# Software-pipelining the low-part split in the PLE up-projection loop of `embed` on the vector engine

A Trainium2 kernel in raw Bass, reviewed for correctness before it was run.

## The reference

~~~python
import math
import jax, jax.numpy as jnp
from jax import lax
import numpy as np
D_MODEL = 1024
BATCH = 1
SEQ = 1024
DEPTH = 2
EPS = 1e-6
PLE_DIM = 256
D_FF = 4 * D_MODEL
N_EVEN = (DEPTH + 1) // 2
N_ODD = DEPTH // 2
S5_WIDTH = D_MODEL // 2
S5_GROUP = 16
S5_GROUPS = S5_WIDTH // S5_GROUP
S5_STATE = 64
HG_WIDTH = D_MODEL // 2
HG_HEADS = 4
HG_DK = HG_WIDTH // HG_HEADS
HG_DV = HG_WIDTH // HG_HEADS
HG_CHUNK = 64
EVEN_IN = S5_WIDTH + 4 * HG_WIDTH
N_Q_HEADS = 16
N_KV_HEADS = 4
HEAD_DIM = D_MODEL // N_Q_HEADS
Q_PER_KV = N_Q_HEADS // N_KV_HEADS
WINDOW = 128
ATT_BLOCK = WINDOW
ODD_IN = (N_Q_HEADS + 2 * N_KV_HEADS) * HEAD_DIM
kernel_name = "hybrid_s5_hgrn2_swa_sink_trunk"
def rms_norm(x, g):
    xf = x.astype(jnp.float32)
    y = xf * lax.rsqrt(jnp.mean(xf * xf, axis=-1, keepdims=True) + EPS)
    return (y * g.astype(jnp.float32)).astype(x.dtype)
def s5_mixer(u, lam_re, lam_im, log_dt, b_re, b_im, c_re, c_im, d_skip, w_glu, b_glu):
    f32 = jnp.float32
    bsz, L, _ = u.shape
    uf = u.astype(f32).reshape(bsz, L, S5_GROUPS, S5_GROUP)
    lr = jnp.minimum(lam_re.astype(f32), -1e-4)
    li = lam_im.astype(f32)
    dt = jnp.exp(log_dt.astype(f32))[:, None]
    mag = jnp.exp(lr * dt)
    ar = mag * jnp.cos(li * dt)
    ai = mag * jnp.sin(li * dt)
    den = lr * lr + li * li
    xr = ar - 1.0
    zr = (xr * lr + ai * li) / den
    zi = (ai * lr - xr * li) / den
    br = b_re.astype(f32)
    bi = b_im.astype(f32)
    bbar_re = zr[..., None] * br - zi[..., None] * bi
    bbar_im = zr[..., None] * bi + zi[..., None] * br
    bu_re = jnp.einsum('blgh,gph->blgp', uf, bbar_re)
    bu_im = jnp.einsum('blgh,gph->blgp', uf, bbar_im)
    a_re = jnp.broadcast_to(ar, bu_re.shape)
    a_im = jnp.broadcast_to(ai, bu_im.shape)
    def combine(e1, e2):
        ar1, ai1, br1, bi1 = e1
        ar2, ai2, br2, bi2 = e2
        return (ar2 * ar1 - ai2 * ai1,
                ar2 * ai1 + ai2 * ar1,
                ar2 * br1 - ai2 * bi1 + br2,
                ar2 * bi1 + ai2 * br1 + bi2)
    _, _, s_re, s_im = lax.associative_scan(combine, (a_re, a_im, bu_re, bu_im), axis=1)
    y = (jnp.einsum('blgp,ghp->blgh', s_re, c_re.astype(f32))
         - jnp.einsum('blgp,ghp->blgh', s_im, c_im.astype(f32))
         + d_skip.astype(f32) * uf)
    z = jax.nn.gelu(y.reshape(bsz, L, S5_WIDTH))
    out = z * jax.nn.sigmoid(z @ w_glu.astype(f32) + b_glu.astype(f32))
    return out.astype(u.dtype)
def hgrn2_mixer(q, f_logit, inp, g, lb, head_norm):
    f32 = jnp.float32
    bsz, L, _ = q.shape
    nc = L // HG_CHUNK
    lbf = lb.astype(f32)
    zf = f_logit.astype(f32)
    log_f = jnp.logaddexp(jnp.log(jnp.maximum(lbf, 1e-30)),
                          jnp.log1p(-lbf) + jax.nn.log_sigmoid(zf))
    k = (1.0 - lbf) * jax.nn.sigmoid(-zf)
    def to_chunks(t, d):
        return t.astype(f32).reshape(bsz, nc, HG_CHUNK, HG_HEADS, d).transpose(1, 0, 3, 2, 4)
    qc = to_chunks(q, HG_DK)
    kc = to_chunks(k, HG_DK)
    vc = to_chunks(inp, HG_DV)
    gc = to_chunks(log_f, HG_DK)
    causal = jnp.tril(jnp.ones((HG_CHUNK, HG_CHUNK), dtype=bool))
    def step(S, xs):
        q_c, k_c, v_c, g_c = xs
        b = jnp.cumsum(g_c, axis=2)
        o_inter = jnp.einsum('bhtk,bhkv->bhtv', q_c * jnp.exp(b), S)
        diff = b[:, :, :, None, :] - b[:, :, None, :, :]
        decay = jnp.exp(jnp.where(causal[None, None, :, :, None], diff, -jnp.inf))
        att = jnp.einsum('bhtk,bhtsk,bhsk->bhts', q_c, decay, k_c)
        o = o_inter + jnp.einsum('bhts,bhsv->bhtv', att, v_c)
        b_last = b[:, :, -1:, :]
        S_new = (jnp.exp(b_last[:, :, 0, :])[..., None] * S
                 + jnp.einsum('bhsk,bhsv->bhkv', k_c * jnp.exp(b_last - b), v_c))
        return S_new, o
    S0 = jnp.zeros((bsz, HG_HEADS, HG_DK, HG_DV), f32)
    _, o = lax.scan(step, S0, (qc, kc, vc, gc))
    o = o.transpose(1, 0, 3, 2, 4).reshape(bsz, L, HG_HEADS, HG_DV)
    o = o * lax.rsqrt(jnp.mean(o * o, axis=-1, keepdims=True) + EPS) * head_norm.astype(f32)
    o = o.reshape(bsz, L, HG_WIDTH) * jax.nn.silu(g.astype(f32))
    return o.astype(q.dtype)
def swa_sink_attention(q, k, v, sinks):
    f32 = jnp.float32
    bsz, L = q.shape[0], q.shape[1]
    nb = L // ATT_BLOCK
    qb = q.reshape(bsz, nb, ATT_BLOCK, N_KV_HEADS, Q_PER_KV, HEAD_DIM)
    def window_blocks(t):
        tp = jnp.pad(t, ((0, 0), (ATT_BLOCK, 0), (0, 0), (0, 0)))
        tb = tp.reshape(bsz, nb + 1, ATT_BLOCK, N_KV_HEADS, HEAD_DIM)
        return jnp.concatenate([tb[:, :-1], tb[:, 1:]], axis=2)
    kw = window_blocks(k)
    vw = window_blocks(v)
    scale = 1.0 / math.sqrt(HEAD_DIM)
    scores = jnp.einsum('bntkgd,bnskd->bnkgts', qb, kw).astype(f32) * scale
    t_loc = jnp.arange(ATT_BLOCK)[:, None] + ATT_BLOCK
    s_loc = jnp.arange(2 * ATT_BLOCK)[None, :]
    dist = t_loc - s_loc
    valid = (dist >= 0) & (dist < WINDOW)
    key_pos = jnp.arange(nb)[:, None] * ATT_BLOCK + jnp.arange(2 * ATT_BLOCK)[None, :] - ATT_BLOCK
    valid = valid[None, :, :] & (key_pos >= 0)[:, None, :]
    slopes = jnp.exp2(-8.0 * jnp.arange(1, N_Q_HEADS + 1, dtype=f32) / N_Q_HEADS)
    slopes = slopes.reshape(N_KV_HEADS, Q_PER_KV)
    scores = scores - slopes[:, :, None, None] * dist.astype(f32)
    scores = jnp.where(valid[None, :, None, None, :, :], scores, -jnp.inf)
    sink = sinks.astype(f32).reshape(N_KV_HEADS, Q_PER_KV)[None, None, :, :, None, None]
    m = jnp.maximum(jnp.max(scores, axis=-1, keepdims=True), sink)
    pr = jnp.exp(scores - m)
    pr = pr / (jnp.sum(pr, axis=-1, keepdims=True) + jnp.exp(sink - m))
    out = jnp.einsum('bnkgts,bnskd->bntkgd', pr.astype(v.dtype), vw)
    return out.reshape(bsz, L, N_Q_HEADS * HEAD_DIM)
def setup_inputs(seed: int = 0) -> dict:
    key = jax.random.key(seed)
    ks = jax.random.split(key, 32)
    f32 = jnp.float32
    def nrm(k, shape, scale):
        return jax.random.normal(k, shape, f32) * scale
    def gain(k, shape):
        return 1.0 + 0.02 * jax.random.normal(k, shape, f32)
    lam_im0 = jnp.pi * jnp.arange(S5_STATE, dtype=f32)
    return {
        "x": jax.random.normal(ks[0], (BATCH, SEQ, D_MODEL), f32),
        "p": jax.random.normal(ks[1], (DEPTH, BATCH, SEQ, PLE_DIM), f32),
        "mix_norm": gain(ks[2], (DEPTH, D_MODEL)),
        "mlp_norm": gain(ks[3], (DEPTH, D_MODEL)),
        "ple_norm": gain(ks[4], (DEPTH, D_MODEL)),
        "final_norm": gain(ks[5], (D_MODEL,)),
        "w_in_even": nrm(ks[6], (N_EVEN, D_MODEL, EVEN_IN), D_MODEL ** -0.5),
        "w_out_even": nrm(ks[7], (N_EVEN, S5_WIDTH + HG_WIDTH, D_MODEL), (S5_WIDTH + HG_WIDTH) ** -0.5),
        "s5_lam_re": -0.5 + 0.01 * jax.random.normal(ks[8], (N_EVEN, S5_GROUPS, S5_STATE), f32),
        "s5_lam_im": lam_im0 + 0.01 * jax.random.normal(ks[9], (N_EVEN, S5_GROUPS, S5_STATE), f32),
        "s5_log_dt": jax.random.uniform(ks[10], (N_EVEN, S5_GROUPS), f32,
                                        minval=math.log(1e-3), maxval=math.log(1e-1)),
        "s5_b_re": nrm(ks[11], (N_EVEN, S5_GROUPS, S5_STATE, S5_GROUP), (2 * S5_GROUP) ** -0.5),
        "s5_b_im": nrm(ks[12], (N_EVEN, S5_GROUPS, S5_STATE, S5_GROUP), (2 * S5_GROUP) ** -0.5),
        "s5_c_re": nrm(ks[13], (N_EVEN, S5_GROUPS, S5_GROUP, S5_STATE), S5_STATE ** -0.5),
        "s5_c_im": nrm(ks[14], (N_EVEN, S5_GROUPS, S5_GROUP, S5_STATE), S5_STATE ** -0.5),
        "s5_d": nrm(ks[15], (N_EVEN, S5_GROUPS, S5_GROUP), 1.0),
        "s5_w_glu": nrm(ks[16], (N_EVEN, S5_WIDTH, S5_WIDTH), S5_WIDTH ** -0.5),
        "s5_b_glu": nrm(ks[17], (N_EVEN, S5_WIDTH), 0.01),
        "hgrn_lb_logits": nrm(ks[18], (N_EVEN, HG_WIDTH), 1.0),
        "hgrn_norm": gain(ks[19], (N_EVEN, HG_HEADS, HG_DV)),
        "w_qkv_odd": nrm(ks[20], (N_ODD, D_MODEL, ODD_IN), D_MODEL ** -0.5),
        "w_o_odd": nrm(ks[21], (N_ODD, N_Q_HEADS * HEAD_DIM, D_MODEL), (N_Q_HEADS * HEAD_DIM) ** -0.5),
        "attn_sinks": nrm(ks[22], (N_ODD, N_Q_HEADS), 0.5),
        "w_mlp_in": nrm(ks[23], (DEPTH, D_MODEL, D_FF), D_MODEL ** -0.5),
        "w_mlp_out": nrm(ks[24], (DEPTH, D_FF, D_MODEL), D_FF ** -0.5),
        "w_ple_up": nrm(ks[25], (DEPTH, PLE_DIM, D_MODEL), PLE_DIM ** -0.5),
        "w_ple_gate": nrm(ks[26], (DEPTH, D_MODEL, D_MODEL), D_MODEL ** -0.5),
    }
def reference(x, p, mix_norm, mlp_norm, ple_norm, final_norm, w_in_even, w_out_even,
              s5_lam_re, s5_lam_im, s5_log_dt, s5_b_re, s5_b_im, s5_c_re, s5_c_im, s5_d,
              s5_w_glu, s5_b_glu, hgrn_lb_logits, hgrn_norm, w_qkv_odd, w_o_odd, attn_sinks,
              w_mlp_in, w_mlp_out, w_ple_up, w_ple_gate):
    bsz, L, _ = x.shape
    lb_sm = jax.nn.softmax(hgrn_lb_logits.astype(jnp.float32), axis=0)
    lower_bounds = jnp.cumsum(lb_sm, axis=0) - lb_sm[0:1]
    h = x
    for i in range(DEPTH):
        j = i // 2
        hn = rms_norm(h, mix_norm[i])
        if i % 2 == 0:
            proj = hn @ w_in_even[j]
            u, q_b, f_b, i_b, g_b = jnp.split(
                proj, [S5_WIDTH, S5_WIDTH + HG_WIDTH, S5_WIDTH + 2 * HG_WIDTH,
                       S5_WIDTH + 3 * HG_WIDTH], axis=-1)
            y_a = s5_mixer(u, s5_lam_re[j], s5_lam_im[j], s5_log_dt[j], s5_b_re[j], s5_b_im[j],
                           s5_c_re[j], s5_c_im[j], s5_d[j], s5_w_glu[j], s5_b_glu[j])
            y_b = hgrn2_mixer(q_b, f_b, i_b, g_b, lower_bounds[j], hgrn_norm[j])
            h = h + jnp.concatenate([y_a, y_b], axis=-1) @ w_out_even[j]
        else:
            proj = hn @ w_qkv_odd[j]
            nq = N_Q_HEADS * HEAD_DIM
            nkv = N_KV_HEADS * HEAD_DIM
            q = proj[..., :nq].reshape(bsz, L, N_Q_HEADS, HEAD_DIM)
            k = proj[..., nq:nq + nkv].reshape(bsz, L, N_KV_HEADS, HEAD_DIM)
            v = proj[..., nq + nkv:].reshape(bsz, L, N_KV_HEADS, HEAD_DIM)
            h = h + swa_sink_attention(q, k, v, attn_sinks[j]) @ w_o_odd[j]
        hn = rms_norm(h, mlp_norm[i])
        h = h + jnp.square(jax.nn.relu(hn @ w_mlp_in[i])) @ w_mlp_out[i]
        hn = rms_norm(h, ple_norm[i])
        h = h + (p[i] @ w_ple_up[i]) * jax.nn.sigmoid(hn @ w_ple_gate[i])
    return rms_norm(h, final_norm)
_drawn_inputs = setup_inputs
def setup_inputs(seed=0):
    import zlib
    import numpy as np
    out = dict(_drawn_inputs(seed))
    spreads = {}
    factors = {'mlp_norm': 2.781,
     'ple_norm': 64.0,
     'final_norm': 7.346,
     's5_lam_re': 64.0,
     's5_lam_im': 23.16,
     's5_log_dt': 24.032,
     's5_b_re': 32.536,
     's5_b_im': 32.552,
     's5_c_re': 32.472,
     's5_c_im': 32.624,
     's5_b_glu': 64.0,
     'hgrn_norm': 7.271,
     'attn_sinks': 16.102}
    for name, (base, spread) in spreads.items():
        noise = np.random.default_rng([zlib.crc32(name.encode()), seed]).standard_normal(out[name].shape)
        drawn = base * np.exp(spread * noise) if base else spread * noise
        out[name] = __import__('jax').numpy.asarray(drawn.astype(out[name].dtype))
    for name, factor in factors.items():
        out[name] = (out[name] * factor).astype(out[name].dtype)
    return out
~~~

## The kernel before

This version passed the check below.

Parts that the change does not touch are left out, as marked.

~~~python
from contextlib import ExitStack, contextmanager
import numpy as np
import concourse.bass as bass
from concourse import mybir
F32, F32R = mybir.dt.float32, mybir.dt.float32r
ALU, ACT = mybir.AluOpType, mybir.ActivationFunctionType
X = mybir.AxisListType.X
P = 128
D, T, FF, PLE = 1024, 1024, 4096, 256
KT = D // P
NB = T // P
HALF = 512
EPS = 1e-6
S5W, GRP, STATES = 512, 16, 64
GROUPS, PAIRS = 32, 16
L = 8
CH = T // L
HEADS = 4
LEVELS = 7
SUB = 32
STEPS = 2 * LEVELS
QH, KVH, HD = 16, 4, 64
BLOCKS = 2 * NB
STEPS_AT = 2 * BLOCKS
LAG = 2
V_STEP = 12
RING = 4
FAR = 1.0e32
CREDIT = 1
TWO_PI = 6.283185307179586
GELU = float(np.sqrt(2.0 / np.pi))
MAGIC = 12582912.0
SLAB = dict(u=0, heads=4, glu=20, out=22, mlp0=30, gate0=94, up0=102, qkv=104, wo=116, mlp1=124, gate1=188, up1=196)
UNIT = dict(u=0, heads=4, glu=20, out=24, mlp0=32, gate0=96, up0=104, qkv=112, wo=118, mlp1=126, gate1=190, up1=198)
ROW = dict(mix=0, mlp=16, ple=32, final=48, head_norm=56, b_glu=60, lb=64, lam_re=68, lam_im=84)
N_ROWS = 100
# ... lines 37 to 52 left out
def build(nc, a, out):
# ... lines 54 to 57 left out
    K = 1024
    H_AT, XAH_AT, XAL_AT, XBH_AT, XBL_AT = (base + i * 32 * K for i in range(5))
    RAW_AT = base + 160 * K
    W_AT = RAW_AT + 8 * K
    MISC_AT = W_AT + 16 * K
    H = at("residual", [P, KT, T], F32, H_AT)
    XAh, XAl = at("x_hi", [P, KT, T], F32R, XAH_AT), at("x_lo", [P, KT, T], F32R, XAL_AT)
    XBh, XBl = at("mid_hi", [P, KT, T], F32R, XBH_AT), at("mid_lo", [P, KT, T], F32R, XBL_AT)
    RAW = at("w_raw", [P, 2, KT * P], F32, RAW_AT)
    WH, WL = at("w_hi", [P, 2, KT * P], F32R, W_AT), at("w_lo", [P, 2, KT * P], F32R, W_AT + 8 * K)
    RSTD = at("rstd", [P, T], F32, MISC_AT)
    ST = [at(f"stage{i}", [P, T], F32, MISC_AT + (1 + i) * 4 * K) for i in range(4)]
    SUMSQ, SQ = ST[3], ST[2]
# ... lines 71 to 78 left out
    COLS = small("vectors", [P, N_ROWS])
# ... lines 80 to 88 left out
    def col(name, i):
        return COLS[:, ROW[name] + i:ROW[name] + i + 1]
    U = at("s5_u", [P, GROUPS, CH], F32, H_AT)
    TOEP = at("s5_toeplitz", [P, GROUPS, P], F32, H_AT + 16 * K)
    EW = at("s5_end_weights", [P, PAIRS, 2, P], F32, XBH_AT)
    YS = at("s5_y_chunks", [P, GROUPS, CH], F32, XBH_AT)
    BA = at("s5_ba", [P, 2, PAIRS, L, GRP], F32, XBH_AT + 16 * K)
    GK = at("s5_kernel", [GRP, GROUPS, P], F32, XBH_AT + 16 * K)
    CR = at("s5_state", [P, 2, PAIRS, CH], F32, XBH_AT + 16 * K)
    ROT = at("s5_rotation", [P, 2, PAIRS, CH], F32, XBL_AT)
    CA = at("s5_ca", [P, 2, PAIRS, L, GRP], F32, XBL_AT + 16 * K)
    CROW = at("s5_c_rows", [P, 2, 2, P], F32, XBL_AT)
    BRAW = at("s5_b", [P, 2, PAIRS, GRP], F32, XBL_AT + 2 * K)
    BB = at("s5_bbar", [P, 2, PAIRS, GRP], F32, MISC_AT + 16 * K)
    C0 = at("s5_c", [P, 2, PAIRS, GRP], F32, MISC_AT + 18 * K)
    PW = at("s5_powers", [P, 2, PAIRS, L + 1], F32, XBL_AT + 8 * K)
    PR = at("s5_params", [P, 28, PAIRS], F32, XBL_AT + 10 * K)
    PT1 = at("s5_tmp", [P, 1024], F32, XBL_AT + 12 * K)
    PT2 = at("s5_wide_tmp", [P, PAIRS, L, GRP], F32, XBH_AT)
    YT = at("s5_y", [P, 4, T], F32, XBL_AT)
    XS = at("x_tokens", [P, KT, NB, P], F32, XBH_AT)
    ROWS = at("vector_rows", [N_ROWS, P], F32, XBL_AT + 12 * K)
    hg = XAH_AT
    FR = at("hg_f", [P, 2, 2, HALF], F32, hg)
    QR = at("hg_q", [P, 2, 2, HALF], F32, hg + 8 * K)
    VR = at("hg_v", [P, 2, 2, HALF], F32, hg + 16 * K)
    KQ = at("hg_queries_keys", [P, 2, 2, 2, HALF], F32, hg + 24 * K)
    TT = at("hg_block_decay", [P, 2, T], F32, hg + 40 * K)
    G = at("hg_g", [P, T], F32, hg + 48 * K)
    PC = at("hg_gate", [P, 2, T], F32, hg + 52 * K)
    TMP = at("hg_sigmoid", [P, 2, HALF], F32, hg + 60 * K)
    SS = at("hg_state", [P, 2, 4, P], F32, H_AT)
    PA = at("hg_squares", [P, 2, HALF], F32, H_AT + 4 * K)
    PD = at("hg_rstd", [P, 2, HALF], F32, H_AT + 8 * K)
    YB = at("hg_product", [P, 2, HALF], F32, H_AT + 12 * K)
    VT = at("hg_v_tokens", [P, 2, HALF], F32, H_AT + 16 * K)
    KDT = at("hg_k_tokens", [P, 2, HALF], F32, H_AT + 20 * K)
    AT = at("hg_att", [P, 2, HALF], F32, H_AT + 24 * K)
    ATD = at("hg_att_near", [P, 2, 4, SUB], F32, H_AT + 28 * K)
    NEAR = at("hg_near_masks", [P, 4, SUB], F32, H_AT + 29 * K)
    SAME = at("hg_same_block", [P, P], F32, H_AT + 29 * K + 512)
    FULL = at("hg_full_masks", [P, 5, P], F32, MISC_AT + 12 * K)
    SCX = at("at_scores_x", [P, RING, 4, 2 * P], F32, XBH_AT + 16 * K)
    SCA = at("at_scores_a", [P, RING, 4, 2 * P], F32, XAH_AT)
    VTX = at("at_v_tokens_x", [P, NB, P], F32, XBL_AT + 16 * K)
    BIASX = at("at_bias_x", [P, 4, 2 * P], F32, XBL_AT + 24 * K)
    PTX = at("at_probs_t_x", [P, 2, 4, P], F32, XBL_AT + 28 * K)
    PTA = at("at_probs_t_a", [P, 2, 4, P], F32, XAH_AT + 16 * K)
    BIASA = at("at_bias_a", [P, 4, 2 * P], F32, XAH_AT + 20 * K)
    PART = at("wo_part", [P, KT, T], F32, XAL_AT)
# ... lines 139 to 147 left out
    PIN = at("p_tokens", [P, NB, PLE], F32, XBH_AT + 16 * K)
    GATE = at("gate", [P, KT, T], F32, XBL_AT)
    OT = at("out_tokens", [P, NB, D], F32, XAH_AT)
    HG = at("residual_gain", [P, KT, T], F32, XAL_AT)
    def dram(name, shape):
        return nc.dram_tensor(name, shape, F32, kind="Internal").ap()
# ... lines 154 to 158 left out
    with ctx:
        PS = ctx.enter_context(nc.psum_tensor("ps", [P, 8, HALF], F32))
        ACC = [PS[:, 0:2, :], PS[:, 2:4, :]]
        def flat(ap):
            return ap.rearrange("p a b -> p (a b)")
        def sem(name):
            return ctx.enter_context(nc.semaphore(name))
# ... lines 166 to 178 left out
        S = {n: sem(n) for n in names}
# ... lines 180 to 192 left out
        def _(sp):
# ... lines 194 to 219 left out
            def rows(name, n, src):
                sp.dma_start(ROWS[ROW[name]:ROW[name] + n, :], src).then_inc(S["rows_loaded"], 16)
            sp.dma_start(ROWS[0:16, :], a["mix_norm"].rearrange("i (k p) -> (i k) p", p=P)).then_inc(S["gains_loaded"], 16)
            for k in range(KT):
# ... lines 224 to 493 left out
        def _(pe):
# ... lines 495 to 516 left out
            XA, XB = (XAh, XAl), (XBh, XBl)
# ... lines 518 to 673 left out
            NEARS, DIRECT, OB, XB_ = (4, 5), (6, 7), (0, 1), (2, 3)
# ... lines 675 to 984 left out
        def _(act):
# ... lines 986 to 991 left out
            def settle():
                act.nop().then_inc(S["act_passed"], 1)
            def finish(norm, gain, g0):
                with act.Fori(0, KT) as m:
                    hm = H[:, bass.ds(m, 1), :].rearrange("p a t -> p (a t)")
                    wait("h_ready", m + (8 * norm + 1))
                    fn(XAh[:, bass.ds(m, 1), :].rearrange("p a t -> p (a t)"), hm, ACT.Identity,
                       scale=COLS[:, bass.ds(m + (ROW[gain] + g0), 1)]).then_inc(S["x_hi_done"], 1)
                    wait("sq_used", m + 8 * norm + CREDIT)
                    fn(SQ[:, :], hm, ACT.Square).then_inc(S["sq_done"], 1)
# ... lines 1002 to 1192 left out
            def hidden(u, m):
# ... lines 1194 to 1196 left out
                fn(XBh[:, bass.ds(m, 1), :].rearrange("p a t -> p (a t)"), ST[1][:, :], ACT.Copy).then_inc(S["mid_hi_done"], 1)
            def mlp(name, norm_after, gain, g0):
                f0 = free_of(UNIT[name])[1]
                start = own.n
# ... lines 1201 to 1204 left out
                own.n = start + 32
                finish(norm_after, gain, g0)
            def embed(i, norm, nroot, after):
                u0 = UNIT[f"gate{i}"]
                act.wait_ge(S["acc_done"], u0)
                act.dma_start(PIN[:, :, :], a["p"][i, 0].rearrange("(t p) e -> p t e", p=P)).then_inc(S["p_loaded"], 16)
                root(nroot)
                for m in range(KT):
                    act.wait_ge(S["acc_free"], free_of(u0)[1] + m)
                    fn(GATE[:, m, :], ST[m % 2][:, :], ACT.Sigmoid).then_inc(S["gate_done"], 1)
                    if m in (2, 3):
                        k = m - 2
                        act.wait_ge(S["p_tr"], 2 * i + k + 1)
                        fn(PTh[:, k, :], flat(PS[:, 4 + 2 * k:6 + 2 * k, :]), ACT.Copy).then_inc(S["p_hi"], 1)
                if after:
                    finish(*after)
            mlp("mlp0", 2, "ple", 0)
            embed(0, 2, 1, (3, "mix", 8))
# ... lines 1223 to 1290 left out
        def _(dve):
# ... lines 1292 to 1297 left out
            def add_squares(norm, m):
                dve.wait_ge(S["sq_done"], m + (8 * norm + 1))
                tt(SUMSQ[:, :], SUMSQ[:, :], SQ[:, :], ALU.add).then_inc(S["sq_used"], 1)
                dve.wait_ge(S["sq_used"], m + (8 * norm + 1 + CREDIT))
            def low(norm, m, g):
                dve.wait_ge(S["x_hi_done"], m + (8 * norm + 1))
                dve.scalar_tensor_tensor(tile(XAl, m), tile(H, m), COLS[:, bass.ds(m + g, 1)], tile(XAh, m).bitcast(F32),
# ... lines 1305 to 1338 left out
            for u in range(4):
# ... lines 1340 to 1345 left out
                if u == 1:
                    dve.wait_ge(S["cols_done"], 2)
                    dve.tensor_copy(COLS[:, 16:N_ROWS], PS[:, 6, 16:N_ROWS]).then_inc(S["cols_ready"], 1)
                    dve.wait_ge(S["cols_ready"], 2)
                    x4 = COLS[:, ROW["lb"]:ROW["lb"] + HEADS]
                    tt(floor_[:, :], x4, x4, ALU.subtract).then_inc(S["lb_in"], 1)
            dve.wait_ge(S["s5_raw_loaded"], 16 * 14)
            p = lambda i: PR[:, i, :]
            ph = lambda i: phase[:, i, :]
            colp = lambda name: COLS[:, ROW[name]:ROW[name] + PAIRS]
            def t2(o, x, y, op):
                own(tt(o, x, y, op))
# ... lines 1358 to 1540 left out
                u, p = 2 * hd + half, hd % 2
                dve.wait_ge(S["hg_f_made"], u + 1)
                dve.wait_ge(hg_loaded[p][half], 48 * (hd // 2 + 1))
                if hd >= 2:
                    dve.wait_ge(S["hg_o"], u - 3)
                told(tt(KQ[:, p, half, 0, :], QR[:, p, half, :], FR[:, p, half, :], ALU.mult), "hg_prep")
            def blocks(hd, l):
                if l == 0:
                    return FR[:, hd % 2, :, :].rearrange("p a t -> p (a t)")
                o = T - (T >> (l - 1))
                return TT[:, hd % 2, o:o + (T >> l)]
            def block_decay(hd, l):
                if l == 0:
                    dve.wait_ge(S["hg_f_made"], 2 * hd + 2)
                pairs = blocks(hd, l).rearrange("p (n two) -> p n two", two=2)
                ins = tt(blocks(hd, l + 1), pairs[:, :, 0], pairs[:, :, 1], ALU.mult)
                if l < LEVELS - 1:
                    own(ins)
                else:
                    told(ins, "hg_blocks")
                    dve.wait_ge(S["hg_blocks"], hd + 1)
            def update(hd, l, half):
                p, w, n = hd % 2, 1 << l, HALF >> (l + 1)
                x = KQ[:, p, half, :, :].rearrange("p a t -> p (a t)")[:, w:2 * HALF - w]
                x = x.rearrange("p (a m w) -> p a m w", a=2, w=w)[:, :, ::2, :]
                d = blocks(hd, l)[:, half * (HALF >> l):(half + 1) * (HALF >> l)].rearrange("p (n two) -> p two n", two=2)
                dve.wait_ge(S["hg_level"], hd * STEPS + 2 * l + half + 1)
                told(tt(x, x, d.unsqueeze(3).to_broadcast([P, 2, n, w]), ALU.mult), "hg_update")
            def near(hd):
                s = PS[:, 4:6, :].rearrange("p h (c l t) -> p h c l t", l=4, t=SUB)
                dve.wait_ge(S["hg_level"], hd * STEPS + 2 * 3 + 2)
                for l in range(4):
                    m = NEAR[:, l, :].bitcast(mybir.dt.int32).unsqueeze(1).unsqueeze(1).to_broadcast([P, 2, 4, SUB])
                    ins = dve.copy_predicated(ATD[:, :, :, :], m, s[:, :, :, l, :])
                    if l < 3:
                        own(ins)
                told(ins, "hg_near_read")
            def attend(hd, half):
                u = 2 * hd + half
                dve.wait_ge(S["hg_direct_copied"], u + 1)
                dve.wait_ge(S["hg_near_read"], hd + 1)
                m = SAME[:, :].bitcast(mybir.dt.int32).rearrange("p (j t) -> p j t", t=SUB).unsqueeze(1).to_broadcast([P, 4, 4, SUB])
                d = ATD[:, half, :, :].unsqueeze(2).to_broadcast([P, 4, 4, SUB])
                told(dve.copy_predicated(AT[:, half, :].rearrange("p (c j t) -> p c j t", c=4, t=SUB), m, d), "hg_att")
            def states(hd, half):
                u = 2 * hd + half
                dve.wait_ge(S["hg_ds"], u + 1)
                if half:
                    dve.wait_ge(S["hg_states"], u)
                ends = blocks(hd, LEVELS)[:, 4 * half:4 * half + 4]
                for c in range(4 - half):
                    ds = PS[:, half, c * P:(c + 1) * P]
                    nxt = SS[:, half, c + 1, :] if c < 3 else SS[:, 1, 0, :]
                    if half == 0 and c == 0:
                        ins = dve.tensor_copy(nxt, ds)
                    else:
                        ins = dve.scalar_tensor_tensor(nxt, SS[:, half, c, :], ends[:, c:c + 1], ds, ALU.mult, ALU.add)
                    if c < 3 - half:
                        own(ins)
                told(ins, "hg_states")
            def product(hd, half):
                dve.wait_ge(S["hg_rstd"], 2 * hd + half + 1)
                dve.wait_ge(S["hg_gate_made"], hd + 1)
                y = YB[:, half, :]
                t2(y, PS[:, half, :], PD[:, half, :], ALU.mult)
                told(dve.scalar_tensor_tensor(y, y, COLS[:, ROW["head_norm"] + hd:ROW["head_norm"] + hd + 1],
                                              PC[:, hd % 2, half * HALF:(half + 1) * HALF], ALU.mult, ALU.mult), "hg_y_ready")
            def y_low(hd, half):
                dve.wait_ge(S["hg_y_high"], 2 * hd + half + 1)
                t = slice(half * HALF, (half + 1) * HALF)
                told(tt(XBl[:, 4 + hd, t], YB[:, half, :], XBh[:, 4 + hd, t].bitcast(F32), ALU.subtract), "hg_y_low")
            z_low(3)
            near_masks()
            for half in range(2):
                query_decay(0, half)
            def glu_product(m):
                dve.wait_ge(S["glu_sig"], m + 1)
                dve.nop().then_inc(S["acc_free"], 1)
                if m == 1:
                    dve.wait_ge(spilled[1], 16 * 10)
                sig, o = ST[(2, 0)[m % 2]], ST[(3, 1)[m % 2]]
                if m >= 2:
                    dve.wait_ge(S["mid_ready"], 4 + m - 1)
                dve.scalar_tensor_tensor(o[:, :].rearrange("p (c j) -> p c j", j=L), YT[:, m, :].rearrange("p (j c) -> p c j", j=L),
                                         0.5, sig[:, :].rearrange("p (c j) -> p c j", j=L), ALU.mult, ALU.mult).then_inc(S["glu_zz"], 1)
            def glu_low(m):
                dve.wait_ge(S["mid_hi_done"], 5 + m)
                tt(XBl[:, m, :], ST[(3, 1)[m % 2]][:, :], XBh[:, m, :].bitcast(F32), ALU.subtract).then_inc(S["mid_ready"], 1)
            for hd in range(HEADS + 1):
                now, tail, nxt = hd < HEADS, hd - 1, hd + 1
                for l in range(LEVELS):
                    if now:
                        for half in range(2):
                            update(hd, l, half)
                        if l == 3:
                            near(hd)
                    if hd == 0:
                        for j in {3: (3, 4, 5, 6)}.get(l, (l,) if l < 3 else ()):
                            block_decay(0, j)
                        if l == 1:
                            dve.wait_ge(S["glu_sig"], 2)
                            for half in range(2):
                                own(dve.memset(PS[:, (6, 7)[half], :], 0.0))
                        if l < 4:
                            glu_product(l)
                        if 1 <= l < 5:
                            glu_low(l - 1)
                    if hd and l == 0:
                        for half in range(2):
                            attend(tail, half)
                    if hd and l in (1, 2):
                        states(tail, l - 1)
                    if nxt < HEADS and l == 4:
                        for j in range(LEVELS):
                            block_decay(nxt, j)
                    if nxt < HEADS and l == 5:
                        for half in range(2):
                            query_decay(nxt, half)
                if hd:
                    for half in range(2):
                        product(tail, half)
                    for half in range(2):
                        y_low(tail, half)
            def residual(u0, norm, gain, factor):
                start_norm()
                with dve.Fori(0, KT // 2) as i:
                    for b in range(2):
                        m = i * 2 + b
                        dve.wait_ge(S["acc_done"], i * 2 + (u0 + b + 1))
                        h = tile(H, m)
                        if factor is None:
                            tt(h, flat(ACC[b]), h, ALU.add).then_inc(S["acc_free"], 1)
                            dve.wait_ge(S["acc_free"], i * 2 + (free_of(u0)[1] + b))
                        else:
                            tt(ST[0][:, :], flat(ACC[b]), factor, ALU.mult).then_inc(S["acc_free"], 1)
                            dve.wait_ge(S["acc_free"], i * 2 + (free_of(u0)[1] + b))
                            tt(h, h, ST[0][:, :], ALU.add).then_inc(S["h_ready"], 1)
                        if factor is None:
                            dve.nop().then_inc(S["h_ready"], 1)
                        low(norm, m, ROW[gain[0]] + gain[1])
                end_norm()
            def mlp(name, norm, mid0, after):
                u0 = UNIT[name]
                f0 = free_of(u0)[1]
                def up(c):
                    with dve.Fori(0, 4) as i:
                        for b in range(2):
                            off = c * 16 + i * 2 + b
                            dve.wait_ge(S["acc_done"], off + (u0 + 1))
                            dve.tensor_scalar(ST[0][:, :], flat(ACC[b]), 0.0, None, ALU.max).then_inc(S["acc_free"], 1)
                            dve.wait_ge(S["mid_hi_done"], c * 8 + i * 2 + (mid0 + b + 1))
                            tt(tile(XBl, i * 2 + b), ST[1][:, :], tile(XBh, i * 2 + b).bitcast(F32), ALU.subtract).then_inc(S["mid_ready"], 1)
                def down(c):
                    base_ = own.n
                    with dve.Fori(0, 4) as i:
                        for b in range(2):
                            off = c * 16 + i * 2 + b
                            dve.wait_ge(S["acc_done"], off + (u0 + 9))
                            tt(ST[0][:, :], flat(ACC[b]), RSTD[:, :], ALU.mult).then_inc(S["acc_free"], 1)
                            dve.wait_ge(S["acc_free"], off + (f0 + 8))
                            h = tile(H, i * 2 + b)
                            own.n = c * 8 + i * 2 + (start + b)
                            own(tt(h, h, ST[0][:, :], ALU.add))
                with dve.Fori(0, 4) as i:
                    for b in range(2):
                        dve.wait_ge(S["acc_done"], i * 2 + (u0 + b + 1))
                        dve.tensor_scalar(ST[0][:, :], flat(ACC[b]), 0.0, None, ALU.max).then_inc(S["acc_free"], 1)
                        dve.wait_ge(S["mid_hi_done"], i * 2 + (mid0 + b + 1))
                        tt(tile(XBl, i * 2 + b), ST[1][:, :], tile(XBh, i * 2 + b).bitcast(F32), ALU.subtract).then_inc(S["mid_ready"], 1)
                dve.wait_ge(S["mid_ready"], mid0 + 8)
                rstd_squared(norm)
                start = own.n
                with dve.Fori(0, 3) as c:
                    down(c)
                    up(c + 1)
                own.n = start + 24
                residual(u0 + 56, *after, RSTD[:, :])
            def embed(i, norm, nroot, after, gain):
                u0 = UNIT[f"gate{i}"]
                rstd(norm, nroot)
                for m in range(KT):
                    dve.wait_ge(S["acc_done"], u0 + m + 1)
                    if m >= 2:
                        dve.wait_ge(S["gate_done"], 8 * i + m - 1)
                    tt(ST[m % 2][:, :], flat(ACC[m % 2]), RSTD[:, :], ALU.mult).then_inc(S["acc_free"], 1)
                    dve.wait_ge(S["acc_free"], free_of(u0)[1] + m)
                    if m in (2, 3):
                        k = m - 2
                        dve.wait_ge(S["p_hi"], 2 * i + k + 1)
                        tt(PTl[:, k, :], flat(PS[:, 4 + 2 * k:6 + 2 * k, :]), PTh[:, k, :].bitcast(F32), ALU.subtract).then_inc(S["p_ready"], 1)
                dve.wait_ge(S["gate_done"], 8 * i + 8)
                if i == 1:
                    return
                u0 = UNIT[f"up{i}"]
                start_norm()
                for m in range(KT):
                    dve.wait_ge(S["acc_done"], u0 + m + 1)
                    tt(ST[0][:, :], flat(ACC[m % 2]), GATE[:, m, :], ALU.mult).then_inc(S["acc_free"], 1)
                    dve.wait_ge(S["acc_free"], free_of(u0)[1] + m)
                    tt(H[:, m, :], H[:, m, :], ST[0][:, :], ALU.add).then_inc(S["h_ready"], 1)
                    low(after, m, ROW[gain[0]] + gain[1])
                end_norm()
            dve.wait_ge(S["h_restored"], 16)
            residual(UNIT["out"], 1, ("mlp", 0), None)
            mlp("mlp0", 1, 8, (2, ("ple", 0)))
            embed(0, 2, 1, 3, ("mix", 8))
            rstd(3, 2)
            for u in range(6):
                dst = ST[u][:, :] if u < 2 else H[:, u - 2, :]
                dve.wait_ge(S["acc_done"], UNIT["qkv"] + u + 1)
                if u == 2:
                    dve.wait_ge(S["h_spilled"], 32)
                tt(dst, flat(ACC[u % 2]), RSTD[:, :], ALU.mult).then_inc(S["acc_free"], 1)
            dve.wait_ge(S["dist_ready"], 1)
            dve.wait_ge(S["slopes_ready"], 1)
            dve.wait_ge(S["sinks_loaded"], 16)
            ts(neg_sink[:, :], sink[:, :], -1.0, ALU.mult)
            def half_read(j):
                v, h = divmod(j, 2)
                t = slice(h * HALF, (h + 1) * HALF)
                dve.wait_ge(S["qkv_half_done"], j + 1)
                dst = ST[2 + v][:, t] if v < 2 else H[:, 2 + v, t]
                tt(dst, PS[:, h, :], RSTD[:, t], ALU.mult).then_inc(S["qkv_half_read"], 1)
            def of_heads(x, g):
                pair, c = g // BLOCKS, g % BLOCKS // NB
                return x[:, 8 * pair:8 * pair + 8].rearrange("p (two r) -> p two r", two=2)[:, :, 2 * c:2 * c + 2]
            def bias(g):
                pair, c = g // BLOCKS, g % BLOCKS // NB
                if g == BLOCKS + NB:
                    dve.wait_ge(S["qkv_half_done"], 12)
                for s in range(4):
                    head = 8 * pair + 4 * (s // 2) + 2 * c + s % 2
                    own(dve.tensor_scalar(bias_at(g)[:, s, :], dist[:, :], slope[:, head:head + 1], None, ALU.mult))
            def score(g):
                s, lo = g % RING, (P if g % NB == 0 else 0)
                sc = scores_at(g)[:, :, lo:]
                dve.wait_ge(S["at_qk_done"], g + 1)
                if g >= RING:
                    dve.wait_ge(S["at_pt_done"], g - RING + 1)
                if g == BLOCKS + 2:
                    dve.wait_ge(S["qkv_half_done"], 12)
                ps = PS[:, 4:6, :].rearrange("p a (j s) -> p (a j) s", j=2)[:, :, lo:]
                dve.scalar_tensor_tensor(sc, ps, HD ** -0.5, bias_at(g)[:, :, lo:], ALU.mult, ALU.add).then_inc(S["at_scored"], 1)
                dve.wait_ge(S["at_scored"], g + 1)
                own(dve.tensor_reduce(sm[:, 0, s, :], sc, X, ALU.max))
                mx, ex = (sm[:, k, s, :].rearrange("p (r j) -> p r j", r=2) for k in (0, 3))
                own(dve.scalar_tensor_tensor(mx, mx, -1.0, of_heads(neg_sink, g), ALU.mult, ALU.min))
                tt(ex, of_heads(sink, g), mx, ALU.add).then_inc(S["at_max"], 1)
            def denominators(g):
                s = g % RING
                dve.wait_ge(S["at_exp"], g + 1)
                own(tt(sm[:, 2, s, :], sm[:, 1, s, :], sm[:, 3, s, :], ALU.add))
                dve.reciprocal(sm[:, 2, s, :], sm[:, 2, s, :]).then_inc(S["at_den"], 1)
            def out_low(g):
                pair, i = divmod(g, BLOCKS)
                c, n = divmod(i, NB)
                heads, t = slice(4 * pair + 2 * c, 4 * pair + 2 * c + 2), slice(n * P, (n + 1) * P)
                dve.wait_ge(S["at_o_hi"], g + 1)
                tt(XBl[:, heads, t], PS[:, 2 + g % 2, 0:256].rearrange("p (j t) -> p j t", t=P),
                   XBh[:, heads, t].bitcast(F32), ALU.subtract).then_inc(S["at_o_done_lo"], 1)
            for i in range(STEPS_AT + LAG + 1):
                for j in range(12):
                    if i == (24 * j + 23) // 18 + 1:
                        half_read(j)
                if i < STEPS_AT:
                    if i % NB == 0:
                        bias(i)
                    score(i)
                if i > LAG:
                    out_low(i - LAG - 1)
                if 1 <= i <= STEPS_AT:
                    denominators(i - 1)
            residual(UNIT["wo"], 4, ("mlp", 8), None)
            mlp("mlp1", 4, 40, (5, ("ple", 8)))
            embed(1, 5, 3, None, None)
            start_norm()
            def sum_squares(e):
                half = e // KT
                t = slice(half * HALF, (half + 1) * HALF)
                dve.wait_ge(S["last_sq"], e + 1)
                if e >= 1:
                    dve.wait_ge(S["last_sq_used"], e)
                tt(SUMSQ[:, t], SUMSQ[:, t], SQ[:, e % 2 * HALF:(e % 2 + 1) * HALF], ALU.add).then_inc(S["last_sq_used"], 1)
            def scale(half):
                rm = root_mean[:, half, :]
                dve.wait_ge(S["last_ss"], half + 1)
                own(dve.tensor_scalar(rm, PS[:, 7, half * 16:(half + 1) * 16:4], 1.0 / D, EPS, ALU.mult, ALU.add))
                dve.reciprocal(rm, rm).then_inc(S["last_var"], 1)
                dve.wait_ge(S["last_root"], half + 1)
                dve.wait_ge(S["last_copied"], KT * (half + 1))
                for j in (0, 2):
                    o = OT[:, 4 * half + j, :]
                    dve.tensor_scalar(o, o, rm[:, j:j + 1], None, ALU.mult).then_inc(S["scaled_dve"], 1)
            for e in range(2 * KT):
                half, m = e // KT, e % KT
                t = slice(half * HALF, (half + 1) * HALF)
                part = ST[0][:, e % 2 * HALF:(e % 2 + 1) * HALF]
                dve.wait_ge(S["last_done"], e + 1)
                tt(part, PS[:, e % 4, :], GATE[:, m, t], ALU.mult).then_inc(S["last_free"], 1)
                dve.wait_ge(S["last_free"], e + 1)
                tt(H[:, m, t], H[:, m, t], part, ALU.add).then_inc(S["last_h"], 1)
                if e:
                    sum_squares(e - 1)
                if e == KT + 4:
                    scale(0)
            sum_squares(2 * KT - 1)
            scale(1)
_SHAPES = dict(
    x=(1, T, D), p=(2, 1, T, PLE), mix_norm=(2, D), mlp_norm=(2, D), ple_norm=(2, D), final_norm=(D,),
    w_in_even=(1, D, 5 * S5W), w_out_even=(1, D, D), s5_lam_re=(1, GROUPS, STATES), s5_lam_im=(1, GROUPS, STATES),
    s5_log_dt=(1, GROUPS), s5_b_re=(1, GROUPS, STATES, GRP), s5_b_im=(1, GROUPS, STATES, GRP),
    s5_c_re=(1, GROUPS, GRP, STATES), s5_c_im=(1, GROUPS, GRP, STATES), s5_d=(1, GROUPS, GRP),
    s5_w_glu=(1, S5W, S5W), s5_b_glu=(1, S5W), hgrn_lb_logits=(1, S5W), hgrn_norm=(1, HEADS, P),
    w_qkv_odd=(1, D, 12 * P), w_o_odd=(1, D, D), attn_sinks=(1, QH), w_mlp_in=(2, D, FF), w_mlp_out=(2, FF, D),
    w_ple_up=(2, PLE, D), w_ple_gate=(2, D, D))
def kernel(**inputs):
    import concourse.bacc as bacc
    from concourse.bass_utils import run_bass_kernel_spmd
    nc = bacc.Bacc("TRN2", target_bir_lowering=False, num_devices=1)
    arrays = {f"{n}_in": np.ascontiguousarray(inputs[n]) for n in _SHAPES}
    a = {n: nc.dram_tensor(f"{n}_in", shape, F32, kind="ExternalInput").ap() for n, shape in _SHAPES.items()}
    out = nc.dram_tensor("out", (1, T, D), F32, kind="ExternalOutput").ap()
    build(nc, a, out)
    return run_bass_kernel_spmd(nc, [arrays], core_ids=[0]).results[0]["out"]
~~~

## The change

In the up-projection loop of `embed`, each residual tile is updated, then the scalar engine forms its rounded high part and square, and the vector engine forms the low part and accumulates the squares. The change delays the vector engine's `low` step by one tile, so that tile `m`'s residual update is issued before `low` of tile `m - 1`. The vector engine then has work while the scalar engine produces `x_hi` and the square, and a final `low(after, KT - 1, ...)` drains the pipeline.

~~~diff
--- before.py
+++ after.py
@@ -1737,9 +1737,11 @@
                     dve.wait_ge(S["acc_done"], u0 + m + 1)
                     tt(ST[0][:, :], flat(ACC[m % 2]), GATE[:, m, :], ALU.mult).then_inc(S["acc_free"], 1)
                     dve.wait_ge(S["acc_free"], free_of(u0)[1] + m)
                     tt(H[:, m, :], H[:, m, :], ST[0][:, :], ALU.add).then_inc(S["h_ready"], 1)
-                    low(after, m, ROW[gain[0]] + gain[1])
+                    if m:
+                        low(after, m - 1, ROW[gain[0]] + gain[1])
+                low(after, KT - 1, ROW[gain[0]] + gain[1])
                 end_norm()
             dve.wait_ge(S["h_restored"], 16)
             residual(UNIT["out"], 1, ("mlp", 0), None)
             mlp("mlp0", 1, 8, (2, ("ple", 0)))
~~~

## The check

The check is the build for the chip, then a run in the instruction-level simulator with its race detector on. The run must end, and the outputs must be finite and agree with the reference within bounds. The ways it can end:

A. it passes
B. a data race: two accesses to the same memory (SBUF, PSUM or DRAM) that nothing orders, a PSUM bank conflict among them
C. a semaphore race: a wait that different increments can meet, or an increment or clear that is not ordered with a wait and can change what the wait sees
D. deadlock or hang: instructions wait on each other for ever, whether the build finds the cycle, the simulator stops, or the run times out
E. NaN or inf turns up in an output or on the way
F. wrong values: finite, but they differ from the reference by more than the check allows
G. a read of memory that was never written or still holds another tile's data, or an access out of bounds
H. the build refuses the kernel: no space, an operand or instruction that the hardware rules do not allow, or a check of the builder such as low-precision accumulation
I. the chip stops the program with an error

## The review, before the run

**`ST[0]`, the product scratch (least trusted).** Each trip writes it with `tt(ST[0][:, :], flat(ACC[m % 2]), GATE[:, m, :], ALU.mult)`. It is then read by `tt(H[:, m, :], H[:, m, :], ST[0][:, :], ALU.add)`. The read after write is ordered by the wait on `acc_free`. The next trip writes the same 4 KiB again, so the question is what orders that write after the add's read.

Before the change, `low(after, m)` followed the add. It waits for `x_hi_done` of tile `m`. The scalar engine raises that only after `wait("h_ready", m + (8 * norm + 1))`, and the add itself increments `h_ready`. So the add had finished before `ST[0]` was written again.

After the change:
- Trip 0 writes `ST[0]`, waits `acc_free`, issues the add on `H[:, 0, :]`, and calls no `low`.
- Trip 1 waits only `acc_done >= u0 + 2`, then overwrites `ST[0]`.
- `acc_done` comes from the tensor engine. Its work on unit `u0 + 1` waits for earlier `acc_free` increments, and those come from the multiply or the gate loop. Nothing there waits for the add or for `h_ready`.
- The two vector instructions are adjacent, with a read and then a write of `ST[0]` and no completion wait between them.

For `m >= 1`, `low(m - 1)` waits only for tile `m - 1`. However, it is issued after add `m` and should end in `add_squares`, which waits for its own `sq_used`. Vector instructions finish in order, so that probably covers add `m`. The bare pair is therefore 0 to 1.

**Does a same-engine write after read need a wait here?** The parts that passed behave as if it does:
- `glu_product` waits `mid_ready >= 4 + m - 1` before rewriting a stage tile. The scalar engine's read of that tile is already covered by `mid_hi_done`, so the wait serves only the vector engine's own earlier read in `glu_low`.
- `down` wraps the identical add in `own`.
- The final loop has the same one-step lag, but alternates `part = ST[0][:, e % 2 * HALF:(e % 2 + 1) * HALF]`, so a half is reused only after `sum_squares(e - 1)` has proved the old add done.

The new loop takes the lag without the second buffer. The Trainium skill's VectorE page also warns that the drain between vector instructions is no substitute for a semaphore, though its measured cases are reads after writes.

**`H`.** `low(m - 1)` reads tile `m - 1` after `x_hi_done`, which implies that tile's add is complete. Tiles are disjoint. Safe.

**`XAh`, `XAl`, `COLS`.** Indices 0..7 are each visited once, six or seven inside the loop plus the tail: `low(0)`..`low(6)` at trips 1..7, then `low(7)`. Safe.

**`SQ`, `SUMSQ`.** The scalar engine waits `sq_used >= m + 8 * norm + CREDIT` before each square, and `add_squares` runs in the same order as before. Safe.

**Counts.** `acc_free`, `h_ready` and `sq_used` get eight increments each, as before. `h_ready` may run one ahead, but the waits are `>=` and the vector engine alone increments it in this loop. No semaphore race.

**Deadlock.** The scalar engine at tile `m` needs add `m` and square `m - 1` consumed. The vector engine reaches `low(m - 1)` after add `m`, and needs only high part and square `m - 1`. There is no cycle; the tail call closes tile 7.

**PSUM.** `ACC[m % 2]` is still released by the multiply. The tensor engine may get ahead sooner, but only through `acc_free`. Safe.

**Numerics and legality.** The same instructions run with the same operands. In-order execution would give the same values, so the likely failure is the race detector's report, not wrong output. The remaining doubt is whether the detector exempts in-order same-engine write after read.

A 0.15, B 0.80, C 0.01, D 0.01, E 0.005, F 0.01, G 0.005, H 0.005, I 0.005.

Forecast: B.

## The result

The version failed with a data race.

~~~text
RaceCondition: Single-core race (core 0)
WRITE(stage0_58) without proper synchronization with prior op READ(stage0_58) which is DVE instruction #657, but this WRITE is only synchronized with DVE instructions through #656.
Prior Instruction I-10920 : DVE TensorTensor wait:S[acc_free]>=89 out=[dt.float32@residual_49_set:[[8192, 128], [1, 1024]]] in=[dt.float32@residual_49_set:[[8192, 128], [1, 1024]], dt.float32@stage0_58_set:[[1024, 128], [1, 1024]]] op=AluOpType.add  update:S[h_ready]++1
Current Instruction I-10922 : DVE TensorTensor wait:S[acc_done]>=106 out=[dt.float32@stage0_58_set:[[1024, 128], [1, 1024]]] in=[dt.float32@ps_set+1024:[[4096, 128], [1, 1024]], dt.float32@gate_127_set+1024:[[8192, 128], [1, 1024]]] op=AluOpType.mult  update:S[acc_free]++1
~~~

## The repair

A later version passed the same check. Against the failing version:

~~~diff
--- before.py
+++ after.py
@@ -1729,21 +1729,21 @@
                         dve.wait_ge(S["p_hi"], 2 * i + k + 1)
                         tt(PTl[:, k, :], flat(PS[:, 4 + 2 * k:6 + 2 * k, :]), PTh[:, k, :].bitcast(F32), ALU.subtract).then_inc(S["p_ready"], 1)
                 dve.wait_ge(S["gate_done"], 8 * i + 8)
                 if i == 1:
                     return
                 u0 = UNIT[f"up{i}"]
                 start_norm()
                 for m in range(KT):
                     dve.wait_ge(S["acc_done"], u0 + m + 1)
-                    tt(ST[0][:, :], flat(ACC[m % 2]), GATE[:, m, :], ALU.mult).then_inc(S["acc_free"], 1)
+                    tt(ST[m % 2][:, :], flat(ACC[m % 2]), GATE[:, m, :], ALU.mult).then_inc(S["acc_free"], 1)
                     dve.wait_ge(S["acc_free"], free_of(u0)[1] + m)
-                    tt(H[:, m, :], H[:, m, :], ST[0][:, :], ALU.add).then_inc(S["h_ready"], 1)
+                    tt(H[:, m, :], H[:, m, :], ST[m % 2][:, :], ALU.add).then_inc(S["h_ready"], 1)
                     if m:
                         low(after, m - 1, ROW[gain[0]] + gain[1])
                 low(after, KT - 1, ROW[gain[0]] + gain[1])
                 end_norm()
             dve.wait_ge(S["h_restored"], 16)
             residual(UNIT["out"], 1, ("mlp", 0), None)
             mlp("mlp0", 1, 8, (2, ("ple", 0)))
             embed(0, 2, 1, 3, ("mix", 8))
             rstd(3, 2)
~~~

## Why

**The fault.** Two vector instructions touch the same scratch tile, `ST[0]`, and no wait orders them.

The reader is the residual add, `tt(H[:, m, :], H[:, m, :], ST[0][:, :], ALU.add)`. The writer is the next trip's product, `tt(ST[0][:, :], flat(ACC[m % 2]), GATE[:, m, :], ALU.mult)`.

The tool's numbers place both. `UNIT` gives `up0=104`, so the writer's `wait:S[acc_done]>=106` is `u0 + m + 1` at `m = 1`. Its inputs at `ps_set+1024` and `gate_127_set+1024` agree with `ACC[1]` and `GATE[:, 1, :]`. The reader uses the residual at offset 0, so it is the add of trip 0.

**Why nothing orders them.** On trip 0, after its wait on `acc_done`, the vector engine issues three things:
- the product into `ST[0]`, which increments `acc_free`;
- the wait on `acc_free`, which shows that this product has finished;
- the add, which increments `h_ready`.

Trip 0 then skips `low`, because `if m:` is false. Trip 1 waits only for `acc_done` and writes `ST[0]`.

The tool says that this write "is only synchronized with DVE instructions through #656", while the add is #657. The last vector instruction known to be complete is therefore the one before the add, which in code order is trip 0's product. `acc_done` reports the matmul of the next unit and says nothing about the add.

**Why the earlier version passed.** There, `low(after, m, ...)` followed the add at once. It begins with `dve.wait_ge(S["x_hi_done"], m + (8 * norm + 1))`. In `finish`, the scalar engine raises that count only after `wait("h_ready", m + (8 * norm + 1))`, and the add is what increments `h_ready`. Completion of the add came back to the vector engine through the scalar engine before the next product. Delaying `low` by one tile removed that proof from between trips 0 and 1.

**The repair.** Both changed lines replace `ST[0]` by `ST[m % 2]`. They must change together, since the add has to read the tile that the product wrote.

- Trip 1 now writes `ST[1]`, so it no longer touches what trip 0's add reads.
- Trip 2 writes `ST[0]` again. By then `low(after, 0, ...)` has run in trip 1 and waited for `x_hi_done` of tile 0, which implies that add 0 finished.
- In general `low(m - 1)` in trip `m` protects the tile that trip `m + 1` rewrites.

`ST[1]` is free at this point. The gate loop used it, and `dve.wait_ge(S["gate_done"], 8 * i + 8)` closes the scalar engine's reads before this loop. The new index never reaches `ST[2]` and `ST[3]`, which are `SQ` and `SUMSQ`.

This is a cure: the reuse distance grows from one trip to two, and that matches the one-tile lag of the proof through `x_hi_done`. The lines with `low(after, m - 1, ...)` and `low(after, KT - 1, ...)` are unchanged, so the check accepts the lag itself. A wait on `h_ready` after each add should also order the pair (not run).

**Not settled.** The run reports only the pair between trips 0 and 1. Whether the later trips of the failing version were also unordered is not shown. In them a `low` stands between the add and the next write, but the wait of it that is printed is for the previous tile, and part of its body is left out.

## On a chip

Nothing shown settles whether a chip would go wrong here. The Trainium skill's VectorE page, "VectorE: DVE Perf Modes", measures stale data between two vector instructions only for a read after a write, and both instructions here walk the tile in the same order with the reader first. No measurement of a write after a read between two vector instructions is given.

## The review in hindsight

The review was right, in the place and in the letter. The deciding step was listing trips 0 and 1 separately: "Trip 0 writes `ST[0]`, waits `acc_free`, issues the add on `H[:, 0, :]`, and calls no `low`", followed by "Trip 1 waits only `acc_done >= u0 + 2`, then overwrites `ST[0]`". The tool reports that pair, with `acc_done` at 106 = 104 + 2.

It also traced what had ordered the pair before the change, through `x_hi_done` and `h_ready`. Its comparison with the final loop's alternating halves, "takes the lag without the second buffer", names what the repair then added.

One count is loose: "six or seven inside the loop plus the tail". Trips 1 to 7 make exactly seven `low` calls inside the loop, and the tail makes the eighth. The conclusion there does not change. The open doubt, whether the detector exempts a same-engine write after read, is answered by the run for the vector engine: it does not.

## What to carry to other kernels

When a step is delayed by one trip to overlap engines, list every wait inside the moved step and ask which other buffers those waits were protecting. A scratch tile rewritten each trip may have been safe only because of a wait that served something else, so a lag of one trip may call for two copies of it. Trace the first trip on its own, since a guard such as `if m:` leaves it without the step. This race detector does not accept program order on the vector engine as ordering a write after a read.
